# A change to a kernel

A Trainium2 kernel in raw Bass. Each change is traced through the code before it is run; then its result is given, and at the end why.

## The inputs

From the reference program:

~~~python
D_MODEL = 1024
BATCH = 1
SEQ = 1024
DEPTH = 2
DEC_BATCH = 1
DEC_SEQ = 32
PAST_LEN = 512
CHUNK = 64
QBLK = 128
PLE_DIM = 256
ROPE_THETA = 500000.0
EPS = 1e-6
NEG_INF = -1e30
A_HEADS = 8
A_DH = 64
A_WIDTH = A_HEADS * 2 * A_DH
A_ROT = A_DH // 4
B_HEADS = 16
B_DH = 64
B_WIDTH = B_HEADS * B_DH
N_A = (DEPTH + 1) // 2
N_B = DEPTH // 2
kernel_name = 'hybrid_diffattn_stickbreak_stream_step'
_drawn_inputs = setup_inputs
def setup_inputs(seed: int = 0) -> dict:
    key = jax.random.key(seed)
    ks = jax.random.split(key, 24)
    f32 = jnp.float32
    def nrm(k, shape, scale=1.0):
        return jax.random.normal(k, shape, f32) * scale
    return {
        'x_prompt': nrm(ks[0], (BATCH, SEQ, D_MODEL)),
        'x_sample': nrm(ks[1], (DEC_BATCH, DEC_SEQ, D_MODEL)),
        'cache_a_k': nrm(ks[2], (N_A, DEC_BATCH, PAST_LEN, A_HEADS, 2, A_DH)),
        'cache_a_v': nrm(ks[3], (N_A, DEC_BATCH, PAST_LEN, A_HEADS, 2 * A_DH)),
        'cache_b_k': nrm(ks[4], (N_B, DEC_BATCH, PAST_LEN, B_HEADS, B_DH)),
        'cache_b_v': nrm(ks[5], (N_B, DEC_BATCH, PAST_LEN, B_HEADS, B_DH)),
        'p_prompt': nrm(ks[6], (DEPTH, BATCH, SEQ, PLE_DIM)),
        'p_sample': nrm(ks[7], (DEPTH, DEC_BATCH, DEC_SEQ, PLE_DIM)),
        'a_norm_g': 1.0 + nrm(ks[8], (N_A, D_MODEL), 0.02),
        'a_w_in': nrm(ks[9], (N_A, D_MODEL, 4 * A_WIDTH), D_MODEL ** -0.5),
        'a_lam_q1': nrm(ks[10], (N_A, A_DH), 0.1),
        'a_lam_k1': nrm(ks[11], (N_A, A_DH), 0.1),
        'a_lam_q2': nrm(ks[12], (N_A, A_DH), 0.1),
        'a_lam_k2': nrm(ks[13], (N_A, A_DH), 0.1),
        'a_subln_g': 1.0 + nrm(ks[14], (N_A, 2 * A_DH), 0.02),
        'a_w_out': nrm(ks[15], (N_A, A_WIDTH, D_MODEL), A_WIDTH ** -0.5),
        'b_norm_g': 1.0 + nrm(ks[16], (N_B, D_MODEL), 0.02),
        'b_w_in': nrm(ks[17], (N_B, D_MODEL, 4 * B_WIDTH), D_MODEL ** -0.5),
        'b_w_out': nrm(ks[18], (N_B, B_WIDTH, D_MODEL), B_WIDTH ** -0.5),
        'ple_w_proj': nrm(ks[19], (DEPTH, PLE_DIM, D_MODEL), PLE_DIM ** -0.5),
        'ple_w_gate': nrm(ks[20], (DEPTH, D_MODEL, D_MODEL), D_MODEL ** -0.5),
        'final_norm_g': 1.0 + nrm(ks[21], (D_MODEL,), 0.02),
    }
def setup_inputs(seed=0):
    import zlib
    import numpy as np
    out = dict(_drawn_inputs(seed))
    spreads = {}
    factors = {'a_norm_g': 2.985,
     'a_lam_q1': 8.0,
     'a_subln_g': 7.198,
     'b_norm_g': 8.066,
     'final_norm_g': 7.545,
     'cache_a_v': 2.882,
     'cache_b_k': 2.742,
     'a_lam_q2': 3.006}
    for name, (base, spread) in spreads.items():
        noise = np.random.default_rng([zlib.crc32(name.encode()), seed]).standard_normal(out[name].shape)
        drawn = base * np.exp(spread * noise) if base else spread * noise
        out[name] = __import__('jax').numpy.asarray(drawn.astype(out[name].dtype))
    for name, factor in factors.items():
        out[name] = (out[name] * factor).astype(out[name].dtype)
    return out
~~~

## The kernel

This version passes the check below. Parts that the changes do not touch are left out, as marked.

~~~python
import math
from contextlib import ExitStack
import numpy as np
import concourse.bass as bass
from concourse import mybir
F32 = mybir.dt.float32
F32R = mybir.dt.float32r
ACT = mybir.ActivationFunctionType
ALU = mybir.AluOpType
AX = mybir.AxisListType
P = 128
D = 1024
KT = D // P
SEQ, DEC, PAST = 1024, 32, 512
ROWS = SEQ + DEC
NT = SEQ // P
PADDED = SEQ + P
GROUPS = D // P
DH = 64
STAGES = 4
PB = PAST // P
PLE = 256
PT = PLE // P
CHUNK = 64
# ... lines 25 to 31 stand in the diff
CREDIT = 1
class Count:
    def __init__(self, per, r):
        self.per, self.r, self.seen = per, r, {}
    def nth(self, x, k):
        return self.r * self.per[x] + k + CREDIT
    def before(self, x):
        return self.nth(x, 0)
    def all(self, x):
        return self.nth(x, self.per[x])
    def next(self, x):
        self.seen[x] = self.seen.get(x, 0) + 1
        return self.nth(x, self.seen[x])
# ... lines 45 to 55 left out
def three(pe, out, a, b, start, stop, **kw):
    pairs = [(a[0], b[0]), (a[1], b[0]), (a[0], b[1])]
    for n, (x, y) in enumerate(pairs):
        last = pe.matmul(out, x, y, start=start and n == 0, stop=stop and n == 2, **kw)
    return last
def norm_phase(nc, top, name, x_in, gain, ident, h, y_out=None):
    with ExitStack() as ctx:
        sb = lambda n, s, dt=F32: ctx.enter_context(nc.sbuf_tensor(f"{name}_{n}", s, dt))
# ... lines 64 to 67 left out
        rstd = sb("rstd", [P, 2])
        gb = sb("gb", [P, D])
        ps = ctx.enter_context(nc.psum_tensor(f"{name}_ps", [P, 2, KT, P], F32))
        per = {"gain": 16, "x_even": 16, "x_odd": 16, "sum": 2, "mean": 2, "log": 2, "rstd": 2, "h": 2,
            "turned": 2, "high": 2, "low": 2, "stored_even": 16, "stored_odd": 16, "fill": 1}
        S = semaphores(nc, ctx, name, per)
        loaded, stored = ("x_even", "x_odd"), ("stored_even", "stored_odd")
# ... lines 75 to 133 left out
        if y_out is None:
            @block.tensor
            def _(pe):
                def tile(at, t, u, n):
                    pe.wait_ge(S["h"], at.nth("h", u + 1))
                    pe.wait_ge(S["low"], at.nth("low", u - 1))
                    for k in range(KT):
                        last = pe.transpose(ps[:, u, k, 0:n], hn[0:n, u, k * P:(k + 1) * P], ident[0:n, 0:n])
                    last.then_inc(S["turned"], 1)
                rounds(pe, tile)
def attention_layer(nc, top, name, h, w_in, k_past, v_past, k_out, v_out, o_dram, consts, core):
    ident = consts["ident"]
    with ExitStack() as ctx:
        sb = lambda n, s, dt=F32: ctx.enter_context(nc.sbuf_tensor(f"{name}_{n}", s, dt))
        pb = lambda n, s: ctx.enter_context(nc.psum_tensor(f"{name}_{n}", s, F32))
        w = [sb("w_high", [P, KT, QC], F32R), sb("w_low", [P, KT, QC], F32R)]
        stage = sb("stage", [P, STAGES, QC])
        tok = sb("tok", [P, NT + 1, 3 * P])
        qk = [sb("qk_high", [P, 2, PADDED], F32R), sb("qk_low", [P, 2, PADDED], F32R)]
        kp = sb("kp", [P, PB, P])
# ... lines 154 to 166 stand in the diff
        table.update(core.TABLE)
        S = semaphores(nc, ctx, name, table)
        rows_ready = core.ROWS
        B = dict(tok=tok, qk=qk, kpt=kpt, vp=vp, gate=gate, gtmp=gtmp, o=o, pj=pj, acc=acc, sc=sc,
                 ident=ident, **core.memory(sb))
# ... lines 172 to 226 left out
        def _(act):
# ... lines 228 to 231 left out
            def body(r, more):
                at = Count(table, r)
                act.wait_ge(S["tok_stored"], at.before("tok_stored"))
                act.wait_ge(S["pv"], at.before("pv"))
                def turned_high(n):
                    act.wait_ge(S["turned"], at.next("turned"))
                    if n <= NT:
                        t, m = TILES[n]
                        out, src = qk[0][:, :, t * P:t * P + m], two[:, :, 0:m]
# ... lines 241 to 268 stand in the diff
            start_credits(dve, S)
            dve.memset(qk[0][:, :, ROWS:].bitcast(F32), 0.0)
            dve.memset(qk[1][:, :, ROWS:].bitcast(F32), 0.0)
            for q in range(DEC, P, DEC):
                dve.memset(tok[q:q + DEC, NT, :], 0.0)
            core.prepare(dve, B)
# ... lines 275 to 277 left out
            def body(r, more):
                at = Count(table, r)
                def turned_low(n):
                    dve.wait_ge(S["turned_high"], at.next("turned_high"))
                    if n <= NT:
                        t, m = TILES[n]
                        cols = slice(t * P, t * P + m)
                        out, sub, src = qk[1][:, :, cols], qk[0][:, :, cols], two[:, :, 0:m]
# ... lines 286 to 326 stand in the diff
            pe.wait_ge(S["fill"], 1 + 1)
            def body(r, more):
                at = Count(table, r)
                pe.wait_ge(S["w_low"], at.all("w_low"))
                pe.wait_ge(S[core.PJ_LEFT], at.before(core.PJ_LEFT))
                def project(t, n):
                    pe.wait_ge(S["tok_ready"], at.nth("tok_ready", t - 1))
                    rows = slice(t * P, t * P + n)
                    for k in range(KT):
                        last = three(pe, pj[0:n, t % 2, 0:3 * P], [x[:, k, rows] for x in h],
                                     [x[:, k, 0:3 * P] for x in w], k == 0, k == KT - 1)
                    last.then_inc(S["pj_tok"], 1)
                def turn(n):
                    if n == 0:
                        pe.wait_ge(S["o_ready"], at.before("o_ready"))
                    pe.wait_ge(S["turned_low"], at.nth("turned_low", n))
                    if n <= NT:
                        pe.wait_ge(S[rows_ready], at.nth(rows_ready, n + 1))
                        t, m = TILES[n]
                        if m < P:
                            pe.sem_inc(S["pe_tick"], 1)
                        for a in range(2):
                            last = pe.transpose(acc[:, a * P:a * P + m], tok[0:m, t, a * P:(a + 1) * P],
                                                ident[0:m, 0:m])
                    else:
                        pe.wait_ge(S["past"], at.nth("past", 32))
                        for b in range(PB):
                            last = pe.transpose(acc[:, b * P:(b + 1) * P], kp[:, b, :], ident[:, :])
                    last.then_inc(S["turned"], 1)
                for t, n in TILES:
# ... lines 357 to 384 stand in the diff
        return dict(p=[[sb(f"p{u}{c}", [P, SEQ]) for c in range(2)] for u in range(2)],
                    wt=sb("wt", [P, NT, QC]), mean=sb("mean", [P, P]), eps=sb("eps", [P, 1]),
                    mx=sb("mx", [P, 2, 2]), nm=sb("nm", [P, 2, 2]), sums=sb("sums", [P, 2, 2]),
                    ra=sb("ra", [P, 2, 4, 16]))
    def prepare(self, dve, B):
        dve.memset(B["mean"][:, :], 1.0 / P)
        dve.memset(B["eps"][:, :], EPS)
    def groups_of(self, u):
# ... lines 393 to 399 stand in the diff
            pool.wait_ge(S["rope"], at.nth("rope", t))
            x = tok[0:n, t, 0:2 * P].rearrange("p (c d) -> p c d", d=DH)
            xc, xs = ra[0:n, 0], ra[0:n, 1]
            pool.tensor_tensor(xc, x[:, :, 0:16], self.cos[0:n, t], ALU.mult)
            pool.tensor_tensor(xs, x[:, :, 0:16], self.sin[0:n, t], ALU.mult).then_inc(S["pool_link"], 1)
# ... lines 405 to 411 stand in the diff
            q0, n, nk = self.UNITS[u]
            if u:
                pe.wait_ge(S["probs"], at.nth("probs", 2 * u + c - 1))
            else:
                pe.wait_ge(S["probs"], at.before("probs"))
# ... lines 417 to 422 left out
            for rhs, k, kn in keys:
                last = three(pe, sc[0:n, 2 * c + k // 512, k % 512:k % 512 + kn],
                             [x[f, 0, q0:q0 + n] for x in B["qk"]], rhs, True, True)
            last.then_inc(S["scores"], 1)
        def turn_weights(u):
            q0, n, nk = self.UNITS[u]
            pe.wait_ge(S["weights"], at.nth("weights", u + 1))
            for k0, nb, rows in self.groups_of(u):
# ... lines 431 to 435 left out
                for b in range(nb):
                    k = (k0 + b) * P
                    last = pe.transpose(bank[:, b, :], p[u % 2][0][0:n, k:k + rows], B["ident"][0:n, 0:n])
                last.then_inc(S["w_turned"], 1)
                ring[0] += 1
        def values(c):
            c0, cn = CHUNKS[c]
# ... lines 443 to 447 left out
            if c == 2:
                for b in range(PB):
                    pe.matmul(acc[:, 0:cn], B["vp"][:, b, :], wt[:, b, 0:cn], start=b == 0, stop=False)
                last = pe.matmul(acc[:, 0:cn], B["tok"][0:DEC, NT, 2 * P:], wt[0:DEC, PB, 0:cn],
                                 start=False, stop=True)
            else:
                blocks = 4 * (c + 1)
                for b in range(blocks):
                    q = max(0, b * P - c0)
                    last = pe.matmul(acc[:, q:], B["tok"][:, b, 2 * P:], wt[:, b, q:],
                                     start=b == 0, stop=b == blocks - 1)
            last.then_inc(S["pv"], 1)
        def variance(c):
# ... lines 461 to 470 stand in the diff
            if u >= 1:
# ... lines 472 to 485 stand in the diff
            if u >= 2:
                act.wait_ge(S["w_turned"], at.nth("w_turned", sum(len(self.groups_of(x)) for x in range(u - 1))))
            act.wait_ge(S["neg_max"], at.next("neg_max"))
            act.activation(p[u % 2][c][0:n, 0:nk],
                                  sc[0:n, 2 * c:2 * c + 2, :].rearrange("p a n -> p (a n)")[:, 0:nk],
                                  ACT.Exp, bias=B["nm"][0:n, u % 2, c:c + 1],
                                  accum_out=B["sums"][0:n, u % 2, c:c + 1]).then_inc(S["probs"], 1)
        def move(u):
            q0, n, nk = self.UNITS[u]
            if u in (4, 8):
                act.wait_ge(S["pv"], at.nth("pv", u // 4))
            off = q0 % QC
            for k0, nb, rows in self.groups_of(u):
                act.wait_ge(S["w_turned"], at.next("w_turned"))
                bank = B["pj"][0:rows, ring[0] % 2, 0:nb * n].rearrange("p (b n) -> p b n", n=n)
                act.activation(wt[0:rows, k0:k0 + nb, off:off + n], bank, ACT.Copy).then_inc(S["moved"], 1)
                ring[0] += 1
# ... lines 503 to 510 stand in the diff
            act.activation(r, B["pj"][:, 2, 0:cn], ACT.Ln, bias=B["eps"][:, 0:1]).then_inc(S["log"], 1)
            act.wait_ge(S["log"], at.next("log"))
            act.activation(r, r, ACT.Exp, scale=-0.5).then_inc(S["rstd"], 1)
# ... lines 514 to 528 stand in the diff
            dve.wait_ge(S["scores"], at.next("scores"))
            s = sc[0:n, 2 * c:2 * c + 2, :].rearrange("p a n -> p (a n)")[:, 0:nk]
            if u < NT:
                dve.memset(s[0:CHUNK, nk - CHUNK:nk], NEG).then_inc(S["dve_link"], 1)
                dve.wait_ge(S["dve_link"], at.next("dve_link"))
            dve.reduce_max(mx[0:n, u % 2, c:c + 1], s, AX.X).then_inc(S["dve_link"], 1)
            dve.wait_ge(S["dve_link"], at.next("dve_link"))
            dve.tensor_scalar(nm[0:n, u % 2, c:c + 1], mx[0:n, u % 2, c:c + 1], -1.0, None, ALU.mult).then_inc(S["neg_max"], 1)
        def combine(u):
            q0, n, nk = self.UNITS[u]
            dve.wait_ge(S["probs"], at.next("probs"))
            dve.wait_ge(S["probs"], at.next("probs"))
            s, a, b = sums[0:n, u % 2], p[u % 2][0][0:n, 0:nk], p[u % 2][1][0:n, 0:nk]
            dve.reciprocal(s, s).then_inc(S["dve_link"], 1)
            dve.wait_ge(S["dve_link"], at.next("dve_link"))
            dve.tensor_scalar(s[:, 1:2], s[:, 1:2], self.neg_lam[0:n, 0:1], None, ALU.mult).then_inc(S["dve_link"], 1)
            dve.wait_ge(S["dve_link"], at.next("dve_link"))
            dve.tensor_scalar(b, b, s[:, 1:2], None, ALU.mult).then_inc(S["dve_link"], 1)
            dve.wait_ge(S["dve_link"], at.next("dve_link"))
            dve.scalar_tensor_tensor(out=a, in0=a, scalar=s[:, 0:1], in1=b, op0=ALU.mult, op1=ALU.add).then_inc(S["weights"], 1)
        def finish(c):
            c0, cn = CHUNKS[c]
            out = B["o"][:, c0:c0 + cn]
            dve.wait_ge(S["rstd"], at.next("rstd"))
            dve.tensor_tensor(out, B["acc"][:, 0:cn], out, ALU.mult).then_inc(S["dve_link"], 1)
# ... lines 554 to 567 stand in the diff
class StickBreaking:
# ... lines 569 to 579 stand in the diff
        return dict(m=[sb(f"m{i}", [P, QC]) for i in range(3)], s=[sb(f"s{i}", [P, QC]) for i in range(4)],
                    a=[sb(f"a{i}", [P, QC]) for i in range(4)], r=sb("r", [P, 2, 2, QC]),
                    rs=sb("rs", [P, 2, PB, DEC]), hide=sb("hide", [P, P], F32R),
# ... lines 583 to 590 left out
    def views(self, s, B):
        if self.UNITS[s][0] == 2:
            first = s % self.SLOTS
            assert first + 1 < self.SLOTS
            wide = lambda x: x[:, 0:2 * self.SN].rearrange("p (h n) -> p h n", h=2)
            return B["sc"][:, first:first + 2, 0:self.SN], wide(B["m"][s % 3]), wide(B["s"][s % 4]), wide(B["a"][s % 4])
        q, n, _ = self.span(s)
        return tuple(x[:, q:q + n] for x in (B["sc"][:, s % self.SLOTS, :], B["m"][s % 3], B["s"][s % 4], B["a"][s % 4]))
    def last_of(self, c):
# ... lines 600 to 606 stand in the diff
            c, b, hd = self.UNITS[s]
            slot = sc[:, s % self.SLOTS, :]
# ... lines 609 to 612 left out
            if c == 2:
                for b in range(self.SB):
                    for hd in range(2):
                        f = slice(hd * DH, (hd + 1) * DH)
                        keys = [x[f, b * P:(b + 1) * P] for x in B["kpt"]] if b < PB else [x[f, 1, SEQ:] for x in qk]
                        last = three(pe, self.views(s, B)[0][:, hd, b * DEC:(b + 1) * DEC], keys,
                                     [x[f, 0, SEQ:ROWS] for x in qk], b == 0, True, skip_group_check=True)
            else:
                q, n, _ = self.span(s)
                f = slice(hd * DH, (hd + 1) * DH)
                c0 = c * QC
                last = three(pe, slot[:, q:], [x[f, 1, b * P:(b + 1) * P] for x in qk],
                             [x[f, 0, c0 + q:c0 + QC] for x in qk], True, True, skip_group_check=True)
            last.then_inc(S["z"], 1)
        def after(s):
            c, b, hd = self.UNITS[s]
            slot, _, sp, _ = self.views(s, B)
            add = dict(start=False, stop=True, skip_group_check=True)
# ... lines 631 to 645 left out
        def values(s):
# ... lines 647 to 654 left out
            if c == 2:
                for b in range(self.SB):
                    for hd in range(2):
# ... lines 658 to 660 left out
                        last = pe.matmul(acc[f, 0:DEC], v, a[:, col:col + DEC], start=b == 0,
                                         stop=b == PB, skip_group_check=True)
            else:
                q = self.span(s)[0]
                f = slice(hd * DH, (hd + 1) * DH)
                last = pe.matmul(acc[f, q:], B["tok"][:, b, 2 * P + hd * DH:2 * P + (hd + 1) * DH], a[:, q:],
                                 start=b == 4 * c + 3, stop=b == 0, skip_group_check=True)
            if s == self.last_of(c):
                last.then_inc(S["pv"], 1)
        for s in range(self.N + 3):
            if s < self.N:
                scores(s)
            if 2 <= s < self.N + 2:
# ... lines 674 to 680 stand in the diff
                act.wait_ge(S["clamped"], at.next("clamped"))
                act.activation(m, m, ACT.Exp).then_inc(S["exp"], 1)
                act.wait_ge(S["exp"], at.next("exp"))
                act.activation(m, m, ACT.Ln, bias=1.0).then_inc(S["log"], 1)
            if s >= 2:
                j = s - 2
# ... lines 687 to 696 stand in the diff
            dve.memset(B["r"][:, c, :, :], 0.0).then_inc(S["r_zero"], 1)
        def softplus(s):
# ... lines 699 to 711 left out
                dve.tensor_tensor(sp[:, 0:P], sp[:, 0:P], strict[:, :], ALU.mult).then_inc(S["soft"], 1)
            else:
# ... lines 714 to 716 left out
                dve.tensor_tensor(new, new, strict_sample[:, :, :], ALU.mult).then_inc(S["dve_link"], 1)
                dve.wait_ge(S["dve_link"], at.next("dve_link"))
                rs = B["rs"]
                dve.tensor_copy(rs[:, :, PB - 1, :], new).then_inc(S["dve_link"], 1)
                dve.wait_ge(S["dve_link"], at.next("dve_link"))
                for b in reversed(range(PB - 1)):
                    ins = dve.tensor_tensor(rs[:, :, b, :], rs[:, :, b + 1, :], sp[:, :, (b + 1) * DEC:(b + 2) * DEC],
                                            ALU.add)
                    if b:
                        ins.then_inc(S["dve_link"], 1)
                        dve.wait_ge(S["dve_link"], at.next("dve_link"))
                    else:
                        ins.then_inc(S["soft"], 1)
        def finish(c):
            c0, cn = CHUNKS[c]
            dve.wait_ge(S["pv"], at.next("pv"))
            dve.wait_ge(S[f"o_stored{c}"], at.before(f"o_stored{c}"))
            dve.tensor_tensor(B["o"][:, c0:c0 + cn], B["acc"][:, 0:cn], B["gate"][:, c0:c0 + cn], ALU.mult).then_inc(S["o_ready"], 1)
        for s in range(self.N + 4):
            if s < self.N:
                slot, m, _, _ = self.views(s, B)
                dve.wait_ge(S["z"], at.next("z"))
                if s >= 3:
                    dve.wait_ge(S["soft"], at.nth("soft", s - 2))
                else:
                    dve.wait_ge(S["soft"], at.before("soft"))
                dve.tensor_scalar(m, slot, SOFT_MAX, None, ALU.min).then_inc(S["clamped"], 1)
            if 1 <= s <= self.N:
                softplus(s - 1)
# ... lines 746 to 754 stand in the diff
                q = self.span(s)[0]
                pool.wait_ge(S["soft"], at.nth("soft", s + 1))
# ... lines 757 to 762 stand in the diff
        pb = lambda n, s: ctx.enter_context(nc.psum_tensor(f"{name}_{n}", s, F32))
        NW = 2 * KT + PT
        w = [sb("w_high", [P, NW, D], F32R), sb("w_low", [P, NW, D], F32R)]
        stage = sb("stage", [P, 2, D])
        xt, x1, xo, sig = sb("xt", [P, D]), sb("x1", [P, D]), sb("xo", [P, D]), sb("sig", [P, D])
        pt = sb("pt", [P, PLE])
        ot = sb("ot", [P, KT, P])
        os_ = [sb("o_high", [P, KT, P], F32R), sb("o_low", [P, KT, P], F32R)]
        xs = [sb("x_high", [P, KT, P], F32R), sb("x_low", [P, KT, P], F32R)]
        ps_ = [sb("p_high", [P, PT, P], F32R), sb("p_low", [P, PT, P], F32R)]
        y, xtr, gt, pp = (pb(n, [P, 2, 512]) for n in ("y", "xtr", "gt", "pp"))
# ... lines 774 to 781 stand in the diff
            tile(0, P)
            with eng.Fori(1, NT) as t:
                tile(t, P)
            tile(NT, DEC)
        def done(x, t):
            return (t + 1) * per[x] + CREDIT
# ... lines 788 to 808 left out
        def _(act):
            act.preload_act_table_set("natural_log_exp_and_others")
            act.wait_ge(S["fill"], 1 + 1)
            def o_high(t, n):
# ... lines 813 to 835 stand in the diff
            o_high(0, P)
            for k in range(NW):
                act.wait_ge(S["w_odd" if k % 2 else "w_even"], 16 * (k // 2 + 1) + 1)
                act.activation(w[0][:, k, :], stage[:, k % 2, :], ACT.Copy).then_inc(S["w_high"], 1)
            tile(0, P, first=True)
            with act.Fori(1, NT - 1) as t:
# ... lines 842 to 848 stand in the diff
        def _(dve):
            start_credits(dve, S)
            dve.drain().then_inc(S["fill"], 1)
            def o_low(t, n):
                dve.wait_ge(S["o_high"], done("o_high", t))
                dve.tensor_tensor(os_[1][:, :, 0:n], ot[:, :, 0:n], os_[0][:, :, 0:n].bitcast(F32),
                                  ALU.subtract).then_inc(S["o_low"], 1)
            def residual(t, n):
                dve.wait_ge(S["y"], done("y", t))
                dve.wait_ge(S["x_loaded"], done("x_loaded", t))
                dve.wait_ge(S["copied"], done("copied", t - 1))
# ... lines 860 to 891 stand in the diff
                dve.tensor_tensor(w[1][:, k, :], stage[:, k % 2, :], w[0][:, k, :].bitcast(F32),
                                  ALU.subtract).then_inc(S["w_low"], 1)
            tile(0, P, first=True)
# ... lines 895 to 900 left out
        def _(pe):
            def product(out, n, parts, first_block, blocks):
                for half in range(2):
                    for k in range(blocks):
                        last = three(pe, out[0:n, half, :], [x[:, k, 0:n] for x in parts],
                                     [x[:, first_block + k, half * 512:(half + 1) * 512] for x in w],
                                     k == 0, k == blocks - 1)
# ... lines 908 to 914 stand in the diff
                pe.wait_ge(S["x_out"], done("x_out", t - 1))
                product(pp, n, ps_, 2 * KT, PT)
                product(gt, n, xs, KT, KT).then_inc(S["mixed"], 1)
            def turn(t, n):
                pe.wait_ge(S["x1"], done("x1", t))
                pe.wait_ge(S["p_loaded"], done("p_loaded", t))
                for k in range(KT):
                    pe.transpose(xtr[:, k // 4, k % 4 * P:k % 4 * P + n], x1[0:n, k * P:(k + 1) * P], ident[0:n, 0:n])
                for k in range(PT):
                    last = pe.transpose(y[:, 0, k * P:k * P + n], pt[0:n, k * P:(k + 1) * P], ident[0:n, 0:n])
                last.then_inc(S["turned"], 1)
# ... lines 926 to 937 left out
def head_constants(nc, top, lams, sub_gain, neg_lam, gain):
    lam_init = 0.8 - 0.6 * math.exp(-0.3 * 0)
    with ExitStack() as ctx:
        sb = lambda n, s: ctx.enter_context(nc.sbuf_tensor(f"lam_{n}", s, F32))
        rows, prod, dots = sb("rows", [P, 4, DH]), sb("prod", [P, 2, DH]), sb("dots", [P, 2])
        loaded, step, es = (top.enter_context(nc.semaphore(f"lam_{n}")) for n in ("loaded", "step", "exp"))
# ... lines 944 to 963 left out
def load_constants(nc, top, name, pairs):
    with ExitStack() as ctx:
        loaded = top.enter_context(nc.semaphore(f"{name}_loaded"))
# ... lines 967 to 972 left out
def build(nc, A, out):
    y, ak, av, bk, bv = out
    top = ExitStack()
    with top:
# ... lines 977 to 979 left out
        ident = top.enter_context(nc.sbuf_tensor("ident", [P, P], F32))
        load_constants(nc, top, "ident", [(ident[:, :], A["c_ident"])])
        with ExitStack() as a:
            sb = lambda n, s: a.enter_context(nc.sbuf_tensor(n, s, F32))
# ... lines 984 to 1050 left out
~~~

## The check

Each version is built for the chip and then run in the instruction-level simulator with its race detector on. The run must end, and the outputs must be finite and agree with the reference within bounds. A version can fail by a data race, a semaphore race, a deadlock, NaN or inf, wrong values, a read of memory that it has not written, or a refusal by the build. The simulator fills memory that was never written with NaN and refuses most reads of bytes that still belong to an earlier tile.

## Change 1, to the kernel above

~~~diff
--- before.py
+++ after.py
@@ -25,7 +25,6 @@
 EPS = 1e-6
 QC = 512
 NEG = -1e30
-CLAMP = 80.0
 SOFT_MAX = 40.0
 CHUNKS = [(0, QC), (QC, QC), (SEQ, DEC)]
 TILES = [(t, P) for t in range(NT)] + [(NT, DEC)]
@@ -154,13 +153,14 @@
         vp = sb("vp", [P, PB, P])
         kpt = [sb("kpt_high", [P, PAST], F32R), sb("kpt_low", [P, PAST], F32R)]
         gate = sb("gate", [P, ROWS])
-        gtmp = sb("gtmp", [P, QC])
+        gtmp = sb("gtmp", [P, 2, QC])
         o = sb("o", [P, ROWS])
         pj = pb("pj", [P, 3, 512])
         acc = pb("acc", [P, 512])
         sc = pb("sc", [P, 4, 512])
         table = dict(past=32, w_high=KT, w_low=KT, tok_ready=9, pj_tok=9, turned=10, turned_high=10,
-                     turned_low=10, tok_stored=64, g_ready=3, g_clamped=3, g_exp=3, g_done=3, pv=3,
+                     turned_low=10, tok_stored=64, g_ready=3, g_raw=3, g_clamped=3, g_exp=3, g_log=3,
+                     g_soft=3, g_sig=3, g_done=3, pv=3,
                      o_ready=3, pe_tick=0, fill=1)
         table.update({f"w_loaded{s}": 16 * KT // STAGES for s in range(STAGES)})
         table.update({f"o_stored{c}": 16 for c in range(3)})
@@ -241,28 +241,35 @@
                     else:
                         out, src = kpt[0][:, :], acc[:, :]
                     act.activation(out, src, ACT.Copy).then_inc(S["turned_high"], 1)
-                def g_exp(c):
+                def gate_raw(c):
                     c0, cn = CHUNKS[c]
+                    act.wait_ge(S["g_ready"], at.next("g_ready"))
+                    act.wait_ge(S["o_ready"], at.before("o_ready"))
+                    act.activation(gate[:, c0:c0 + cn], pj[:, 2, 0:cn], ACT.Copy).then_inc(S["g_raw"], 1)
+                def gate_log(c):
+                    g = gtmp[:, c % 2, 0:CHUNKS[c][1]]
                     act.wait_ge(S["g_clamped"], at.next("g_clamped"))
-                    act.activation(gate[:, c0:c0 + cn], gtmp[:, 0:cn], ACT.Exp, scale=-1.0).then_inc(S["g_exp"], 1)
+                    act.activation(g, g, ACT.Exp, scale=-1.0).then_inc(S["g_exp"], 1)
+                    act.wait_ge(S["g_exp"], at.next("g_exp"))
+                    act.activation(g, g, ACT.Ln, bias=1.0).then_inc(S["g_log"], 1)
+                def gate_sigmoid(c):
+                    g = gtmp[:, c % 2, 0:CHUNKS[c][1]]
+                    act.wait_ge(S["g_soft"], at.next("g_soft"))
+                    act.activation(g, g, ACT.Exp, scale=-1.0).then_inc(S["g_sig"], 1)
                 for t, n in TILES:
                     act.wait_ge(S["pj_tok"], at.next("pj_tok"))
                     act.activation(tok[0:n, t, 0:P], pj[0:n, t % 2, 0:P], ACT.Copy, scale=DH ** -0.5)
                     act.activation(tok[0:n, t, P:], pj[0:n, t % 2, P:3 * P], ACT.Copy).then_inc(S["tok_ready"], 1)
                     if t >= 2:
                         turned_high(t - 2)
-                g_exp(0)
-                turned_high(NT - 1)
-                g_exp(1)
-                turned_high(NT)
-                turned_high(NT + 1)
-                g_exp(2)
+                for k in range(NT - 1, NT + 2):
+                    turned_high(k)
                 def next_weights(k):
                     if more:
                         if k == 0:
                             act.wait_ge(S["g_ready"], at.all("g_ready"))
                         split_w_high(act, r + 1, k)
-                core.scalar(act, at, S, B, next_weights)
+                core.scalar(act, at, S, B, next_weights, (gate_raw, gate_log, gate_sigmoid))
             groups(act, body)
         @block.vector
         def _(dve):
@@ -286,41 +293,37 @@
                     else:
                         out, sub, src = kpt[1][:, :], kpt[0][:, :], acc[:, :]
                     dve.tensor_tensor(out, src, sub.bitcast(F32), ALU.subtract).then_inc(S["turned_low"], 1)
-                def clamp_gate(c):
+                def gate_clamp(c):
                     c0, cn = CHUNKS[c]
-                    dve.wait_ge(S["g_ready"], at.next("g_ready"))
-                    dve.tensor_scalar(gtmp[:, 0:cn], pj[:, 2, 0:cn], -CLAMP, None, ALU.max).then_inc(S["g_clamped"], 1)
-                def finish_gate(c):
+                    dve.wait_ge(S["g_raw"], at.next("g_raw"))
+                    if c == 2:
+                        dve.wait_ge(S["g_done"], at.nth("g_done", 1))
+                    dve.tensor_scalar(gtmp[:, c % 2, 0:cn], gate[:, c0:c0 + cn], -SOFT_MAX, None,
+                                      ALU.max).then_inc(S["g_clamped"], 1)
+                def gate_soft(c):
                     c0, cn = CHUNKS[c]
-                    g = gate[:, c0:c0 + cn]
-                    dve.wait_ge(S["g_exp"], at.next("g_exp"))
-                    dve.tensor_scalar(g, g, 1.0, None, ALU.add).then_inc(S["dve_link"], 1)
-                    dve.wait_ge(S["dve_link"], at.next("dve_link"))
-                    dve.reciprocal(g, g).then_inc(S["dve_link"], 1)
-                    dve.wait_ge(S["dve_link"], at.next("dve_link"))
-                    dve.tensor_tensor(g, pj[:, 2, 0:cn], g, ALU.mult).then_inc(S["g_done"], 1)
-                for n in range(NT - 1):
-                    turned_low(n)
-                clamp_gate(0)
-                finish_gate(0)
-                turned_low(NT - 1)
-                clamp_gate(1)
-                finish_gate(1)
-                turned_low(NT)
-                turned_low(NT + 1)
-                clamp_gate(2)
-                finish_gate(2)
+                    g = gtmp[:, c % 2, 0:cn]
+                    dve.wait_ge(S["g_log"], at.next("g_log"))
+                    dve.scalar_tensor_tensor(out=g, in0=gate[:, c0:c0 + cn], scalar=-1.0, in1=g, op0=ALU.mult,
+                                             op1=ALU.max).then_inc(S["g_soft"], 1)
+                for k in range(NT + 2):
+                    turned_low(k)
                 def next_weights(k):
                     if more:
                         split_w_low(dve, r + 1, k)
-                core.vector(dve, at, S, B, next_weights)
+                core.vector(dve, at, S, B, next_weights, (gate_clamp, gate_soft))
             groups(dve, body)
         @block.gpsimd
         def _(pool):
             pool.wait_ge(S["fill"], 1 + 1)
             def body(r, more):
                 at = Count(table, r)
-                core.gpsimd(pool, at, S, B)
+                def gate_product(c):
+                    c0, cn = CHUNKS[c]
+                    g = gate[:, c0:c0 + cn]
+                    pool.wait_ge(S["g_sig"], at.next("g_sig"))
+                    pool.tensor_tensor(g, g, gtmp[:, c % 2, 0:cn], ALU.mult).then_inc(S["g_done"], 1)
+                core.gpsimd(pool, at, S, B, gate_product)
             groups(pool, body)
         @block.tensor
         def _(pe):
@@ -357,28 +360,29 @@
                     project(t, n)
                     if t >= 2:
                         turn(t - 2)
-                for c, (c0, cn) in enumerate(CHUNKS):
-                    pe.wait_ge(S["g_done"], at.nth("g_done", c))
+                for k in range(NT - 1, NT + 2):
+                    turn(k)
+                def gate_project(c):
+                    c0, cn = CHUNKS[c]
                     if c == 0:
                         pe.wait_ge(S[core.G_LEFT], at.before(core.G_LEFT))
+                    else:
+                        pe.wait_ge(S["g_raw"], at.nth("g_raw", c))
                     for k in range(KT):
                         last = three(pe, pj[:, 2, 0:cn], [x[:, k, 3 * P:] for x in w],
                                      [x[:, k, c0:c0 + cn] for x in h], k == 0, k == KT - 1)
                     last.then_inc(S["g_ready"], 1)
-                    if c < 2:
-                        turn(NT - 1 + c)
-                    if c == 1:
-                        turn(NT + 1)
                 pe.wait_ge(S["turned_low"], at.all("turned_low"))
                 pe.wait_ge(S["tok_ready"], at.all("tok_ready"))
-                core.tensor(pe, at, S, B)
+                core.tensor(pe, at, S, B, gate_project)
             groups(pe, body)
 class DifferentialAttention:
     UNITS = [(qb * P, P, (qb + 1) * P) for qb in range(NT)] + [(SEQ, DEC, PAST + DEC)]
     CHUNK_END = {3: 0, 7: 1, 8: 2}
+    GATE_AT = (2, 3, 4)
     ROWS, PJ_LEFT, G_LEFT = "rope", "moved", "rstd"
     TABLE = dict(rope=9, pool_link=9, scores=18, neg_max=18, probs=18, weights=9, w_turned=14, moved=14,
-                 squared=3, var=3, log=3, rstd=3, dve_link=6 + 34 + 27 + 3)
+                 squared=3, var=3, log=3, rstd=3, dve_link=34 + 27 + 3)
     def __init__(self, lam, gain, cos, sin):
         self.neg_lam, self.gain, self.cos, self.sin = lam, gain, cos, sin
     def memory(self, sb):
@@ -393,7 +397,7 @@
         if u == NT:
             return [(0, PB, P), (PB, 1, DEC)]
         return [(k, min(4, u + 1 - k), P) for k in range(0, u + 1, 4)]
-    def gpsimd(self, pool, at, S, B):
+    def gpsimd(self, pool, at, S, B, gate_product):
         tok, ra = B["tok"], B["ra"]
         for t, n in TILES:
             pool.wait_ge(S["tok_ready"], at.next("tok_ready"))
@@ -405,7 +409,9 @@
             pool.wait_ge(S["pool_link"], at.next("pool_link"))
             pool.tensor_tensor(x[:, :, 0:8], xc[:, :, 0:8], xs[:, :, 8:16], ALU.subtract)
             pool.tensor_tensor(x[:, :, 8:16], xc[:, :, 8:16], xs[:, :, 0:8], ALU.add).then_inc(S["rope"], 1)
-    def tensor(self, pe, at, S, B):
+        for c in range(3):
+            gate_product(c)
+    def tensor(self, pe, at, S, B, gate_project):
         sc, pj, acc, wt, p = B["sc"], B["pj"], B["acc"], B["wt"], B["p"]
         ring = [0]
         def score(u, c):
@@ -461,10 +467,10 @@
             cn = CHUNKS[c][1]
             pe.wait_ge(S["squared"], at.next("squared"))
             if c == 0:
-                pe.wait_ge(S["g_done"], at.all("g_done"))
+                pe.wait_ge(S["g_raw"], at.all("g_raw"))
             else:
                 pe.wait_ge(S["rstd"], at.nth("rstd", c))
-            pe.matmul(pj[:, 2, 0:cn], B["mean"][:, :], B["gtmp"][:, 0:cn], start=True, stop=True).then_inc(S["var"], 1)
+            pe.matmul(pj[:, 2, 0:cn], B["mean"][:, :], B["gtmp"][:, 0, 0:cn], start=True, stop=True).then_inc(S["var"], 1)
         for u in range(NT + 1):
             for c in range(2):
                 score(u, c)
@@ -472,14 +478,17 @@
                 turn_weights(u - 1)
                 if u - 1 in self.CHUNK_END:
                     values(self.CHUNK_END[u - 1])
-            if u == 5:
+            if u in self.GATE_AT:
+                gate_project(u - self.GATE_AT[0])
+            if u == 7:
                 variance(0)
         variance(1)
         turn_weights(NT)
         values(2)
         variance(2)
-    def scalar(self, act, at, S, B, next_weights):
+    def scalar(self, act, at, S, B, next_weights, gate):
         p, sc, wt = B["p"], B["sc"], B["wt"]
+        gate_raw, gate_log, gate_sigmoid = gate
         ring = [0]
         def probs(u, c):
             q0, n, nk = self.UNITS[u]
@@ -503,8 +512,8 @@
         def norm(c):
             c0, cn = CHUNKS[c]
             act.wait_ge(S["pv"], at.next("pv"))
-            act.wait_ge(S["g_exp"], at.all("g_exp"))
-            act.activation(B["gtmp"][:, 0:cn], B["acc"][:, 0:cn], ACT.Square).then_inc(S["squared"], 1)
+            act.wait_ge(S["g_done"], at.all("g_done"))
+            act.activation(B["gtmp"][:, 0, 0:cn], B["acc"][:, 0:cn], ACT.Square).then_inc(S["squared"], 1)
             act.wait_ge(S["var"], at.next("var"))
             act.wait_ge(S[f"o_stored{c}"], at.before(f"o_stored{c}"))
             r = B["o"][:, c0:c0 + cn]
@@ -514,15 +523,23 @@
         for u in range(NT + 1):
             for c in range(2):
                 probs(u, c)
-            if u == 5:
-                norm(0)
+            if u - 2 in self.GATE_AT:
+                gate_sigmoid(u - 2 - self.GATE_AT[0])
+            if u - 1 in self.GATE_AT:
+                gate_log(u - 1 - self.GATE_AT[0])
             if u >= 1:
                 move(u - 1)
-                next_weights(u - 1)
+            if u in self.GATE_AT:
+                gate_raw(u - self.GATE_AT[0])
+            if u == 6:
+                norm(0)
+            if u > self.GATE_AT[-1]:
+                next_weights(2 * (u - 5))
+                next_weights(2 * (u - 5) + 1)
         norm(1)
         move(NT)
         norm(2)
-    def vector(self, dve, at, S, B, next_weights):
+    def vector(self, dve, at, S, B, next_weights, gate):
         sc, p, mx, nm, sums = B["sc"], B["p"], B["mx"], B["nm"], B["sums"]
         def maxima(u, c):
             q0, n, nk = self.UNITS[u]
@@ -554,14 +571,21 @@
             dve.wait_ge(S["dve_link"], at.next("dve_link"))
             dve.scalar_tensor_tensor(out=out, in0=out, scalar=self.gain[:, 0:1],
                                             in1=B["gate"][:, c0:c0 + cn], op0=ALU.mult, op1=ALU.mult).then_inc(S["o_ready"], 1)
+        gate_clamp, gate_soft = gate
         for u in range(NT + 1):
+            if u >= 1:
+                combine(u - 1)
             for c in range(2):
                 maxima(u, c)
-            if u >= 1:
-                combine(u - 1)
-                next_weights(u - 1)
-            if u == 5:
+            if u - 2 in self.GATE_AT:
+                gate_soft(u - 2 - self.GATE_AT[0])
+            if u - 1 in self.GATE_AT:
+                gate_clamp(u - 1 - self.GATE_AT[0])
+            if u == 7:
                 finish(0)
+            if u > self.GATE_AT[-1]:
+                next_weights(2 * (u - 5))
+                next_weights(2 * (u - 5) + 1)
         combine(NT)
         finish(1)
         finish(2)
@@ -569,11 +593,12 @@
     UNITS = [(c, b, hd) for c in range(2) for b in reversed(range(4 * (c + 1))) for hd in range(2)] + [(2, 0, 0)]
     N = len(UNITS)
     SLOTS = 4
+    GATE_AT = (4, 8, 12)
     SB = PB + 1
     SN = SB * DEC
-    ROWS, PJ_LEFT, G_LEFT = "tok_ready", "pv", "g_done"
+    ROWS, PJ_LEFT, G_LEFT = "tok_ready", "pv", "g_raw"
     DIAG = sum(c < 2 and b >= 4 * c for c, b, _ in UNITS)
-    TABLE = dict(z=N, clamped=N, exp=N, log=N, soft=N, after=N, a=N, running=24 - 4, r_zero=2, dve_link=6 + DIAG + 5)
+    TABLE = dict(z=N, clamped=N, exp=N, log=N, soft=N, after=N, a=N, running=24 - 4, r_zero=2, dve_link=DIAG + 5)
     def __init__(self, masks):
         self.masks = masks
     def memory(self, sb):
@@ -600,7 +625,7 @@
         return max(s for s, x in enumerate(self.UNITS) if x[0] == c)
     def running_before(self, s):
         return sum(self.UNITS[x][0] < 2 and self.UNITS[x][1] > 0 for x in range(s))
-    def tensor(self, pe, at, S, B):
+    def tensor(self, pe, at, S, B, gate_project):
         sc, acc, qk = B["sc"], B["acc"], B["qk"]
         tri, ones = self.masks["neg_tri"], self.masks["neg_ones"]
         def scores(s):
@@ -674,7 +699,10 @@
                 after(s - 2)
             if s >= 3:
                 values(s - 3)
-    def scalar(self, act, at, S, B, next_weights):
+            if s in self.GATE_AT:
+                gate_project(self.GATE_AT.index(s))
+    def scalar(self, act, at, S, B, next_weights, gate):
+        gate_raw, gate_log, gate_sigmoid = gate
         for s in range(self.N + 2):
             if s < self.N:
                 m = self.views(s, B)[1]
@@ -687,10 +715,17 @@
                 slot, _, _, a = self.views(j, B)
                 act.wait_ge(S["after"], at.next("after"))
                 act.activation(a, slot, ACT.Exp).then_inc(S["a"], 1)
-            if 3 <= s < 3 + 2 * KT and s % 2:
-                next_weights((s - 3) // 2)
-    def vector(self, dve, at, S, B, next_weights):
+            if s - 1 in self.GATE_AT:
+                gate_raw(self.GATE_AT.index(s - 1))
+            if s - 3 in self.GATE_AT:
+                gate_log(self.GATE_AT.index(s - 3))
+            if s - 5 in self.GATE_AT:
+                gate_sigmoid(self.GATE_AT.index(s - 5))
+            if 14 <= s < 14 + KT:
+                next_weights(s - 14)
+    def vector(self, dve, at, S, B, next_weights, gate):
         strict, strict_sample = self.masks["strict"], self.masks["strict_sample"]
+        gate_clamp, gate_soft = gate
         dve.wait_ge(S["running"], at.before("running"))
         dve.wait_ge(S["after"], at.before("after"))
         for c in range(2):
@@ -746,9 +781,13 @@
             for c in range(3):
                 if s - 3 == self.last_of(c):
                     finish(c)
-            if 3 <= s < 3 + 2 * KT and s % 2:
-                next_weights((s - 3) // 2)
-    def gpsimd(self, pool, at, S, B):
+            if s - 2 in self.GATE_AT:
+                gate_clamp(self.GATE_AT.index(s - 2))
+            if s - 4 in self.GATE_AT:
+                gate_soft(self.GATE_AT.index(s - 4))
+            if 14 <= s < 14 + KT:
+                next_weights(s - 14)
+    def gpsimd(self, pool, at, S, B, gate_product):
         pool.wait_ge(S["r_zero"], at.all("r_zero"))
         for s, (c, b, hd) in enumerate(self.UNITS):
             if c < 2 and b > 0:
@@ -757,6 +796,8 @@
                 pool.wait_ge(S["after"], at.nth("after", s + 1))
                 r = B["r"][:, c, hd, q:]
                 pool.tensor_tensor(r, r, B["s"][s % 4][:, q:], ALU.add).then_inc(S["running"], 1)
+            if s - 6 in self.GATE_AT:
+                gate_product(self.GATE_AT.index(s - 6))
 def mix_phase(nc, top, name, x_in, x_out, o_dram, p_in, w_out, w_gate, w_proj, ident):
     with ExitStack() as ctx:
         sb = lambda n, s, dt=F32: ctx.enter_context(nc.sbuf_tensor(f"{name}_{n}", s, dt))
@@ -774,8 +815,9 @@
         flat = lambda b, n: b[0:n, :, :].rearrange("p a n -> p (a n)")
         per = dict(
             w_even=16, w_odd=16, w_high=NW, w_low=NW, o_loaded=16, x_loaded=16, p_loaded=16, o_high=1,
-            o_low=1, y=1, x1=1, turned=1, x_high=1, x_low=1, mixed=1, clamped=1, sig_exp=1, copied=1,
-            x_out=1, stored=16, link=3, fill=1)
+            o_low=1, y=1, x1=1, turned=1, p_high=1, p_low=1, x_high=1, x_low=1, mixed=1, clamped=1, exp=1,
+            log=1, soft=1, sig=1, copied=1,
+            x_out=1, stored=16, link=1, fill=1)
         S = semaphores(nc, ctx, name, per)
         block = ctx.enter_context(nc.Block())
         def rounds(eng, tile):
@@ -813,23 +855,28 @@
                 act.wait_ge(S["o_loaded"], done("o_loaded", t))
                 act.wait_ge(S["y"], done("y", t - 1))
                 act.activation(os_[0][:, :, 0:n], ot[:, :, 0:n], ACT.Copy).then_inc(S["o_high"], 1)
-            def sigmoid_exp(t, n):
+            def sigmoid(t, n):
+                v = sig[0:n, :]
                 act.wait_ge(S["clamped"], done("clamped", t))
-                act.activation(sig[0:n, :], sig[0:n, :], ACT.Exp, scale=-1.0).then_inc(S["sig_exp"], 1)
+                act.activation(v, v, ACT.Exp, scale=-1.0).then_inc(S["exp"], 1)
+                act.wait_ge(S["exp"], done("exp", t))
+                act.activation(v, v, ACT.Ln, bias=1.0).then_inc(S["log"], 1)
+                act.wait_ge(S["soft"], done("soft", t))
+                act.activation(v, v, ACT.Exp, scale=-1.0).then_inc(S["sig"], 1)
             def send(t, n):
                 act.wait_ge(S["x_out"], done("x_out", t))
                 act.dma_start(x_out[bass.ds(t * P, n), :], xo[0:n, :]).then_inc(S["stored"], 16)
             def tile(t, n, first=False, last=False):
-                if not first:
-                    sigmoid_exp(t - 1, P)
-                    send(t - 1, P)
-                act.wait_ge(S["turned"], done("turned", t))
-                act.activation(xs[0][:, :, 0:n], xtr[:, :, :].rearrange("p a (k n) -> p (a k) n", n=P)[:, :, 0:n],
-                               ACT.Copy)
-                act.activation(ps_[0][:, :, 0:n], y[:, 0, 0:2 * P].rearrange("p (k n) -> p k n", n=P)[:, :, 0:n],
-                               ACT.Copy).then_inc(S["x_high"], 1)
                 if not last:
                     o_high(t + 1, DEC if isinstance(t, int) and t == NT - 1 else P)
+                act.wait_ge(S["turned"], done("turned", t))
+                act.activation(ps_[0][:, :, 0:n], y[:, 0, 0:2 * P].rearrange("p (k n) -> p k n", n=P)[:, :, 0:n],
+                               ACT.Copy).then_inc(S["p_high"], 1)
+                act.activation(xs[0][:, :, 0:n], xtr[:, :, :].rearrange("p a (k n) -> p (a k) n", n=P)[:, :, 0:n],
+                               ACT.Copy).then_inc(S["x_high"], 1)
+                if not first:
+                    sigmoid(t - 1, P)
+                    send(t - 1, P)
                 act.wait_ge(S["x1"], done("x1", t))
                 act.wait_ge(S["stored"], done("stored", t - 1))
                 act.activation(xo[0:n, :], x1[0:n, :], ACT.Copy).then_inc(S["copied"], 1)
@@ -842,7 +889,7 @@
                 tile(t, P)
             tile(NT - 1, P)
             tile(NT, DEC, last=True)
-            sigmoid_exp(NT, DEC)
+            sigmoid(NT, DEC)
             send(NT, DEC)
             act.wait_ge(S["stored"], done("stored", NT))
         @block.vector
@@ -860,32 +907,32 @@
                 dve.tensor_tensor(x1[0:n, :], xt[0:n, :], flat(y, n), ALU.add).then_inc(S["x1"], 1)
             def finish(t, n):
                 at = Count(per, t)
-                s = sig[0:n, :]
+                v = sig[0:n, :]
                 dve.wait_ge(S["mixed"], done("mixed", t))
                 dve.wait_ge(S["x_out"], done("x_out", t - 1))
-                dve.tensor_scalar(s, flat(gt, n), -CLAMP, None, ALU.max).then_inc(S["clamped"], 1)
-                dve.wait_ge(S["sig_exp"], done("sig_exp", t))
-                dve.tensor_scalar(s, s, 1.0, None, ALU.add).then_inc(S["link"], 1)
-                dve.wait_ge(S["link"], at.next("link"))
-                dve.reciprocal(s, s).then_inc(S["link"], 1)
-                dve.wait_ge(S["link"], at.next("link"))
-                dve.tensor_tensor(s, flat(pp, n), s, ALU.mult).then_inc(S["link"], 1)
+                dve.tensor_scalar(v, flat(gt, n), -SOFT_MAX, None, ALU.max).then_inc(S["clamped"], 1)
+                dve.wait_ge(S["log"], done("log", t))
+                dve.scalar_tensor_tensor(out=v, in0=flat(gt, n), scalar=-1.0, in1=v, op0=ALU.mult,
+                                         op1=ALU.max).then_inc(S["soft"], 1)
+                dve.wait_ge(S["sig"], done("sig", t))
+                dve.tensor_tensor(v, flat(pp, n), v, ALU.mult).then_inc(S["link"], 1)
                 dve.wait_ge(S["link"], at.next("link"))
                 dve.wait_ge(S["copied"], done("copied", t))
-                dve.tensor_tensor(xo[0:n, :], xo[0:n, :], s, ALU.add).then_inc(S["x_out"], 1)
+                dve.tensor_tensor(xo[0:n, :], xo[0:n, :], v, ALU.add).then_inc(S["x_out"], 1)
             def x_low(t, n):
+                dve.wait_ge(S["p_high"], done("p_high", t))
+                dve.tensor_tensor(ps_[1][:, :, 0:n], y[:, 0, 0:2 * P].rearrange("p (k n) -> p k n", n=P)[:, :, 0:n],
+                                  ps_[0][:, :, 0:n].bitcast(F32), ALU.subtract).then_inc(S["p_low"], 1)
                 dve.wait_ge(S["x_high"], done("x_high", t))
                 dve.tensor_tensor(xs[1][:, :, 0:n], xtr[:, :, :].rearrange("p a (k n) -> p (a k) n", n=P)[:, :, 0:n],
-                                  xs[0][:, :, 0:n].bitcast(F32), ALU.subtract)
-                dve.tensor_tensor(ps_[1][:, :, 0:n], y[:, 0, 0:2 * P].rearrange("p (k n) -> p k n", n=P)[:, :, 0:n],
-                                  ps_[0][:, :, 0:n].bitcast(F32), ALU.subtract).then_inc(S["x_low"], 1)
+                                  xs[0][:, :, 0:n].bitcast(F32), ALU.subtract).then_inc(S["x_low"], 1)
             def tile(t, n, first=False, last=False):
                 residual(t, n)
+                if not last:
+                    o_low(t + 1, DEC if isinstance(t, int) and t == NT - 1 else P)
+                x_low(t, n)
                 if not first:
                     finish(t - 1, P)
-                x_low(t, n)
-                if not last:
-                    o_low(t + 1, DEC if isinstance(t, int) and t == NT - 1 else P)
             o_low(0, P)
             for k in range(NW):
                 dve.wait_ge(S["w_high"], k + 1 + 1)
@@ -908,7 +955,7 @@
                 return last
             def out_product(t, n):
                 pe.wait_ge(S["o_low"], done("o_low", t))
-                pe.wait_ge(S["x_low"], done("x_low", t - 1))
+                pe.wait_ge(S["p_low"], done("p_low", t - 1))
                 product(y, n, os_, 0, KT).then_inc(S["y"], 1)
             def mix(t, n):
                 pe.wait_ge(S["x_low"], done("x_low", t))
~~~

### Trace

1. Hunks in order.
 - `CLAMP` is removed.
 - `gtmp` grows to `[P, 2, QC]`; `table` gains `g_raw`, `g_log`, `g_soft`, `g_sig`.
 - ACT: `g_exp` becomes `gate_raw`, `gate_log`, `gate_sigmoid` (gate, gtmp, PSUM `pj[:,2]`).
 - DVE: `gate_clamp`, `gate_soft`. Pool: `gate_product`.
 - PE: `gate_project` moves into the cores.
 - DifferentialAttention: `GATE_AT = (2, 3, 4)`, `dve_link` loses 6, variance(0) moves from u=5 to u=7, ACT norm(0) from 5 to 6, DVE finish(0) to 7, combine goes ahead of maxima, and next_weights runs in pairs from u=5.
 - StickBreaking: `GATE_AT = (4, 8, 12)`, `G_LEFT` becomes `g_raw`, next_weights at s=14 to 21.
 - mix_phase: sigmoid by Exp, Ln, max, Exp; `p_high`/`p_low` split from `x_high`/`x_low`; `link=1`; tile order changes.

2. Counts. In the A core, DVE links are: maxima 2 per call plus 1 when `u < NT`, so 18 + 16 = 34; combine 3 x 9 = 27; finish 1 x 3. The gate's two links per chunk are gone, which accounts for the removed 6. Each new gate semaphore is incremented once per chunk, 3. mix_phase has one `link` increment left per tile. All agree.

3. Space. gtmp adds 2 KiB per partition. The printed A-layer buffers come to about 124 KiB, and two h buffers of `8*1056*4` bytes each would make about 190 KiB if h is sized by ROWS. That is well under 208 KiB, though some constants are left out.

4. Gate bytes, chunk 0 in A. PE at u=2 writes `pj[:,2]` after `at.before(core.G_LEFT)`. ACT `gate_raw(0)` waits `g_ready`, copies to gate and increments `g_raw`. PE chunk 1 waits `at.nth("g_raw", 1)`, so PSUM bank 2 is not overwritten under the read. DVE clamps gate into gtmp slot 0; ACT does Exp, waits `g_exp`, does Ln; DVE `gate_soft` reads gate after `g_log`; ACT Exp after `g_soft`; Pool multiplies after `g_sig`. Pool touches only SBUF, as the Trainium skill's PSUM page requires. Does chunk 2 overwrite slot 0 early? `dve.wait_ge(S["g_done"], at.nth("g_done", 1))` closes that. Does Square overwrite slot 0 early? norm waits `at.all("g_done")`. Does `gate_raw` overwrite a gate still read by the last round? It waits `o_ready` from before the round.

5. The arithmetic: exp(-max(log(1+exp(-clamp)), -z)) equals sigmoid for ordinary z, and for z below -40 the max picks -z. Values hold. The immediate `scalar=-1.0` has one PSUM input at most.

6. Schedule of A by iteration, round r=0, `more` true since GROUPS is 8.
 - ACT: u=2 raw(0); u=3 log(0), raw(1); u=4 sig(0), log(1), raw(2); u=5 sig(1), log(2), next_weights(0), (1); u=6 probs(6), sig(2), move(5), norm(0), then next_weights(2), (3).
 - DVE: u=3 clamp(0); u=4 soft(0), clamp(1); u=5 combine(4), maxima(5), soft(1), clamp(2), next_weights(0), (1); u=6 combine(5), maxima(6), soft(2), next_weights(2), (3); u=7 combine(6), maxima(7), finish(0).
 - PE: u=4 values(0), gate_project(2); u=7 score(7,0), score(7,1), turn_weights(6), variance(0).

 Up to u=5 each wait names something issued earlier: raw(0) needs turn_weights(1), hence combine(1) at the top of DVE u=2; log(0) needs clamp(0) after maxima(3), whose scores PE issues once probs of unit 2 are in. ACT next_weights(0) waits all three `g_ready`, the last from PE u=4. These proceed.

7. Can ACT leave norm(0) at u=6? Its pv wait is met by values(0) at PE u=4. Its `g_done` wait needs gate_product(2), fed by sig(2), which ACT issues earlier in u=6 after soft(2) at DVE u=6. Square then raises `squared`, and ACT stops at `act.wait_ge(S["var"], at.next("var"))`. The only producer of the first `var` is `if u == 7: variance(0)` on PE.

8. What stands in front of variance(0) on PE? score(7,0) and score(7,1) need probs counts 13 and 14, units (6,0) and (6,1), done on ACT before norm(0). Next is turn_weights(6): `pe.wait_ge(S["weights"], at.nth("weights", u + 1))` asks for 7 weights. The seventh is combine(6), called as `combine(u - 1)` at the top of DVE u=7.

9. Can DVE reach u=7? The end of its u=6 runs `next_weights(2 * (u - 5))` and the next, so k=2 and 3, calling `split_w_low(dve, r + 1, k)`. The body of that helper is left out. The low part of a split is the stage minus the high part, and the sibling code in mix_phase shows it: `dve.wait_ge(S["w_high"], k + 1 + 1)` before subtracting `w[0]`. So k=2 of round 1 must await ACT's split_w_high(r+1, 2). ACT issues that at u=6, below norm(0): `if u == 6: norm(0)` comes ahead of `if u > self.GATE_AT[-1]`.

10. The ring is closed: ACT norm(0) waits `var`; PE variance(0) sits behind turn_weights(6) waiting `weights` 7; DVE combine(6) sits behind next_weights(2) waiting `w_high`; ACT's next_weights(2) sits behind norm(0). Each engine's own stream is in program order and a wait blocks what follows it. Could an older increment meet the w_high wait? Chunks 0 and 1 of round 1 were raised at u=5; chunk 2 is the third and has no other producer. Could the old order have had the same ring? There norm(0) and variance(0) were both at u=5: turn_weights(4) needed combine(4), which on DVE stood before next_weights(4). No ring, so the shift to u=7 makes it.

11. Remaining places. StickBreaking: raw at s+1, clamp at s+2, log at s+3, soft at s+4, sig at s+5, product at s+6, each consumer later than its producer; next_weights starts at 14, after gate_project at s=12, and ACT raw(2) at 13 precedes the `g_ready` wait. In mix_phase, o_low now precedes x_low on DVE while ACT puts o_high first; o_high(t+1) waits y(t), which PE issues after p_low(t-1). out_product overwrites y after `p_low`, whose subtract follows p_high. No loop appears in the printed lines.

12. Weighing. No race was found on the way to round 0's u=6, and the ring depends on fixed program order, so it holds on every schedule. The one hidden line, the w_high wait inside split_w_low, is demanded by the data. The forecast is that ACT, PE and DVE stop for ever in the first head group of the differential attention layer.

Verdict before the run: it deadlocks (chance of passing: 4 in 100).

### Result

The version deadlocked.

~~~text
DeadlockException: Deadlock detected!
simulate(): machine quiescent with 6 timeline(s) still parked — deadlock:
  Core 0: ACT waits for PE, PE waits for DVE, DVE waits for ACT.
  The program has branches, so an instruction said to be still to come may never run.
  Core 0: ACT is stuck at I-8573 (FusedRegOps, just before kernel.py:520): la_var (Sem142) is 1 and must be >= 2. PE I-2615 (Matmult, kernel.py:473) would add 1, but comes 10 instructions after I-2599, where PE is stuck; 5 more instructions would add to it.
  Core 0: PE is stuck at I-2599 (RegisterAlu, just before kernel.py:444): la_weights (Sem138) is 7 and must be >= 8. DVE I-1214 (TensorScalarPtr, kernel.py:565) adds 1 on each pass of its loop, and DVE is stuck in that loop at I-1470; 17 more instructions would add to it.
  Core 0: DVE is stuck at I-1470 (TensorTensor, kernel.py:185): la_w_high (Sem106) is 11 and must be >= 12. ACT I-766 (Activation, kernel.py:182) adds 1 on each pass of its loop, and ACT is stuck in that loop at I-8573; 7 more instructions would add to it.
  Core 0: PL is stuck at I-1840 (RegisterAlu, just before kernel.py:407): la_tok_ready (Sem108) is 10 and must be >= 11. ACT I-559 (Activation, kernel.py:262) adds 1 on each pass of its loop, and ACT is stuck in that loop at I-8573; 17 more instructions would add to it.
  Core 0: SP is stuck at I-8561 (FusedRegOps, just before kernel.py:178): la_w_low (Sem107) is 11 and must be >= 12. DVE I-1421 (TensorTensor, kernel.py:185) adds 1 on each pass of its loop, and DVE is stuck in that loop at I-1470; 7 more instructions would add to it.
~~~

## Trying a fix

Step 10's ring: ACT wants la_var 2, PE la_weights 8, DVE la_w_high 12 (credit 1, round 0's 8, chunks 0, 1, then chunk 2). Norm(0) joins variance(0) at u=7. Also mended: StickBreaking's finish(0) at s=10 reads gate without awaiting Pool's product(0).

~~~diff
--- before.py
+++ after.py
@@ -532,5 +532,5 @@
             if u in self.GATE_AT:
                 gate_raw(u - self.GATE_AT[0])
-            if u == 6:
+            if u == 7:
                 norm(0)
             if u > self.GATE_AT[-1]:
@@ -767,4 +767,5 @@
             dve.wait_ge(S["pv"], at.next("pv"))
             dve.wait_ge(S[f"o_stored{c}"], at.before(f"o_stored{c}"))
+            dve.wait_ge(S["g_done"], at.nth("g_done", c + 1))
             dve.tensor_tensor(B["o"][:, c0:c0 + cn], B["acc"][:, 0:cn], B["gate"][:, c0:c0 + cn], ALU.mult).then_inc(S["o_ready"], 1)
         for s in range(self.N + 4):
@@ -797,6 +798,6 @@
                 r = B["r"][:, c, hd, q:]
                 pool.tensor_tensor(r, r, B["s"][s % 4][:, q:], ALU.add).then_inc(S["running"], 1)
-            if s - 6 in self.GATE_AT:
-                gate_product(self.GATE_AT.index(s - 6))
+            if s - 4 in self.GATE_AT:
+                gate_product(self.GATE_AT.index(s - 4))
 def mix_phase(nc, top, name, x_in, x_out, o_dram, p_in, w_out, w_gate, w_proj, ident):
     with ExitStack() as ctx:
~~~

At u=6 ACT now issues w_high chunk 2 without awaiting var, so DVE reaches combine(6) and PE variance(0). In StickBreaking the new g_done wait at s=10 would close a ring with a product behind after(10); at s - 4 the product needs only after(8) and sig(0), both issued without DVE's later steps. Counts and space stay. The hidden PE order in mix_phase is the remaining risk. Chance of passing: 85 in 100.

The patched version passed the check.

The run confirms that the three patched places together pass in the simulator; the patched version was not run on a chip. The ring is cured: ACT issues splits 2 and 3 before it waits for `var`. The StickBreaking hunks also order the read of `gate` after the product, but no run tested them alone, so the second fault rests on the printed code: DVE reaches `finish(0)` at s=10 before it issues soft 11, which Pool awaits ahead of `product(0)`, so `finish(0)` would read the gate before the product. Given up is the Square of chunk 0 at u=6, which now waits for u=7.

## Why change 1 failed

Each engine runs its waits in program order, so a wait deadlocks when its producer stands behind a step that needs a later step of the waiting engine. In the passing kernel `norm(0)` and `variance(0)` were both at u=5, and `combine(4)` stood before DVE's `next_weights(4)`. Change 1 put `norm(0)` at u=6, ahead of ACT's `next_weights(2)`, and `variance(0)` at u=7, behind `combine(6)`, which DVE reaches only after its own `next_weights(2)`. A chip would hang too: the Trainium skill's page on debugging hangs names an unsatisfiable set of semaphore waits as a cause.

The second rule, by the code: a reader must be ordered after the last writer, by its own wait, through other waits or by an explicit drain or a barrier that drains. DVE used to finish the gate itself, in its own stream; Pool now does. The differential attention layer's `finish` is ordered through the `g_done` wait in `norm` and then `rstd`; StickBreaking's `finish(0)` had no such path, so it needs `g_done`. That wait alone would hang, because the product at s=10 stood behind soft 11, which DVE issues at s=11. In the patched version `product(0)` is at Pool's s=8, behind soft 9 as well as `after(8)` and `sig(0)`, and DVE issues soft 9 at s=9, before `finish(0)`.

The trace in hindsight. Steps 7 to 10 decided it. Step 9 rested on the omitted `split_w_low`; the result settles it. Step 2 is wrong that maxima adds "2 per call" to `dve_link`: it adds 1 per call and 1 more when `u < NT`, which is what 18 + 16 = 34 counts, so the total stands. One clause of step 11, "each consumer later than its producer", holds for the gate steps that it lists but not for the reader of the product, which it leaves out. StickBreaking's `finish(0)` runs on DVE at s=10 (`last_of(0)` is 7) and waited only `pv` and `o_stored0` before reading `gate`. No run showed this second fault, since the first run stopped earlier, in the differential attention layer, and the patched version mends both.

To carry over. When a wait and its producer are moved to different iterations of per-engine loops, list what each engine must finish before both, including interleaved prefetch handshakes, and look for a ring. For a buffer now written by a new engine, check every reader as well, and check that a wait added for one closes no ring of its own.
